# Transformer block with two attention mixers and a convolutional gated FFN

A Trainium2 kernel in raw Bass, and a series of changes to it. Each change is traced through the code, then its result is given.

The kernel takes 256 sequence tokens and 8 decode tokens through two attention mixers, their output projections and a gated FFN with a three-tap convolution. The Sync queue streams the weights in chunks of 1024 columns through a four-slot ring; Scalar copies each chunk into `wh`, Vector subtracts that copy to get the remainder `wl`, and the Tensor engine forms each product from the three matmuls of `mm3`. `make_plan` places the attention stages between the first 84 chunks, and the stages that share PSUM bank 7 are handed on through `misc_ready` and `misc_free`. For the norms after the projections, Scalar squares tiles, Pool adds them into `sqa`, and a ones matmul sums over partitions. Every order between engines, and between dependent instructions on Scalar, Vector or Pool, is an explicit semaphore wait, partly through the counting class `Line`.

## The inputs

The reference program's inputs, by name, type and shape:

~~~text
x_prompt: float32 [1, 256, 2048]
x_sample: float32 [8, 1, 2048]
cache_a_k: float32 [1, 8, 128, 2, 64]
cache_a_v: float32 [1, 8, 128, 2, 64]
cache_b_k: float32 [1, 8, 2048, 16, 64]
cache_b_v: float32 [1, 8, 2048, 16, 64]
state_conv: float32 [1, 8, 2, 5632]
w_in: float32 [1, 2048, 4352]
w_out: float32 [1, 2048, 2048]
attn_sinks: float32 [1, 2, 8]
g_out_a: float32 [1, 1024]
g_out_b: float32 [1, 1024]
g_pre_mix: float32 [1, 2048]
g_post_mix: float32 [1, 2048]
g_pre_ffn: float32 [1, 2048]
g_post_ffn: float32 [1, 2048]
w_gate: float32 [1, 2048, 5632]
w_up: float32 [1, 2048, 5632]
conv_w: float32 [1, 3, 5632]
conv_b: float32 [1, 5632]
w_down: float32 [1, 5632, 2048]
~~~

## The kernel

This version passes the check below. Parts that the changes do not touch are left out, as marked.

~~~python
from contextlib import ExitStack
import numpy as np
import concourse.bass as bass
from concourse import mybir
F32 = mybir.dt.float32
F32R = mybir.dt.float32r
ALU = mybir.AluOpType
ACT = mybir.ActivationFunctionType
AX = mybir.AxisListType
P = 128
D_MODEL, D_FF = 2048, 5632
HD, H_A, KV_A, H_B = 64, 16, 2, 16
SEQ, NDEC, PAST = 256, 8, 2048
TOK = SEQ + NDEC
ROW = 320
ROT, THETA, EPS = 16, 500000.0, 1e-6
SCALE = HD ** -0.5
WINDOW_A = 128
DILATIONS = ((128, 1), (512, 4), (2048, 16))
NEG = 1e30
MT = D_MODEL // P
OT = 8
FT = D_FF // P
CH = 1024
RING = 4
G_IN = 17
G_OUT = D_MODEL // 256
G_FF = D_FF // 256
N_IN, N_OUTA, N_OUTB, N_GU, N_DOWN = G_IN * 4, G_OUT * 2, G_OUT * 2, G_FF * 8, 2 * FT
CHUNKS = N_IN + N_OUTA + N_OUTB + N_GU + N_DOWN
SUMS = MT // 2
OUT_V = 6
STEPS = N_IN + N_OUTA
N_ATT = STEPS
B_OUTB = STEPS
B_GU = B_OUTB + N_OUTB
B_DOWN = B_GU + N_GU
KEYS_B = 320
KB = KEYS_B + 1
KA = WINDOW_A + 1
KSPLIT_B = ((0, 128), (128, 256), (256, KB))
KSPLIT_A = ((0, 65), (65, KA))
C_GPM, C_GQM, C_GPF, C_GQF = 0, 16, 32, 48
C_GOUT = 64
C_SINK = 80
C_SROW = C_SINK + H_A
C_CW = C_SROW + 1
C_CB = C_CW + 3 * FT
C_ST = C_CB + FT
N_PAR = C_ST + FT * 16
T_COS, T_SIN, T_MA, T_MB, T_MD = 0, TOK, 2 * TOK, 2 * TOK + 384, 2 * TOK + 768
N_TAB = T_MD + KB
SWAP = list(range(8, 16)) + list(range(0, 8)) + list(range(16, 32))
def groups_in():
    order = [("kvA", 0, 4)] + [("qA", t, t) for t in range(4)]
    for t in range(4):
        order += [("qB", t, 5 + t), ("kB", t, 9 + t), ("vB", t, 13 + t)]
    return order
GROUPS = groups_in()
GI = {(kind, t): gi for gi, (kind, t, _) in enumerate(GROUPS)}
PAIRS = 16
FIRST = 8
WARM = 13
X_PARTS = ((0, 2), (2, 4), (4, 8), (8, 12), (12, 16))
def part_in(n):
    return (n % 2, n // 2) if n < FIRST else (n // 4, n % 4)
def group_end(gi):
    if gi < 2:
        return FIRST - 1 + gi
    return 4 * (gi + 1) if gi < G_IN else N_IN + 2 * (gi - G_IN + 1)
def make_plan():
    plan = {n: [] for n in range(-1, N_ATT + 1)}
    add = lambda n, *s: plan[n].append(s)
    for gi in range(G_IN):
        add(group_end(gi), "evac", gi)
    for g in range(G_OUT):
        add(N_IN + 2 * g + 2, "evac", G_IN + g)
    add(4, "ss")
    add(5, "ss2")
    add(8, "vtr", 4)
    add(9, "vdec")
    add(9, "aload")
    for p in range(PAIRS):
        n = 9 + 4 * p
        add(n, "S", p)
        add(n + 1, "R", p)
        add(n + 2, "T", p, 0)
        add(n + 3, "T", p, 1)
        add(n + 5, "O", p)
    add(22, "aS")
    add(24, "aR")
    add(26, "aV")
    add(27, "aO")
    for t in range(4):
        e = 12 * t + 32
        add(e + 1, "vtr", t)
        add(e + 2, "vdx", t)
        for v, steps in enumerate(((-3, -2, 0, 4, 5), (1, 3, 6, 7, 8))):
            for kind, at in zip(("qsel", "bS", "bR", "bV", "bO"), steps):
                add(e + at, kind, 2 * t + v)
    for X, q, n in ((0, 0, 28), (0, 1, 42), (1, 0, 64), (1, 1, 76)):
        add(n, "sq", X, q)
        add(n + 1, "N", X, q)
    add(53, "NF", 0)
    add(78, "NF", 1)
    for j in range(OT):
        add(54 + j, "G", 0, j, j + 1)
    for j in range(0, OT, 2):
        add(79 + j // 2, "G", 1, j, j + 2)
    return plan
PLAN = make_plan()
MISC = [s for n in sorted(PLAN) for s in PLAN[n]
        if s[0] in ("ss", "ss2", "vtr", "vdx", "vdec", "aS", "aR", "aV", "aO", "bS", "bR", "bV", "bO", "N", "NF")]
def misc(kind, *args):
    return MISC.index((kind,) + args)
class Line:
    def __init__(self, eng, sem):
        self.eng, self.sem, self.n, self.at = eng, sem, 0, 0
    def do(self, ins):
        ins.then_inc(self.sem, 1)
        self.n += 1
        return self.n
    def need(self, n):
        self.eng.wait_ge(self.sem, self.at + n)
    def step(self, ins):
        self.need(self.do(ins))
    def loop(self, i, per):
        self.at, self.start, self.per = i * per, self.n, per
    def end(self, trips):
        assert self.n - self.start == self.per
        self.at = 0
        self.n = self.start + trips * self.per
def build(nc, d):
    ctx = ExitStack()
    with ctx:
        def sem(name):
            return ctx.enter_context(nc.semaphore(name))
        def sb(name, shape, dt=F32, into=ctx):
            return into.enter_context(nc.sbuf_tensor(name, shape, dt))
# ... lines 140 to 156 left out
        with ExitStack() as att:
            def sa(name, shape, dt=F32):
                return sb(name, shape, dt, att)
# ... lines 160 to 181 left out
            PT = sa("PT", [P, 2, 384])
# ... lines 183 to 196 left out
        NU = SEQ + 2 + 3 * NDEC
        with ExitStack() as ffn:
# ... lines 199 to 202 left out
            U = sb("U", [P, 2, NU], F32, ffn)
# ... lines 204 to 209 left out
        def per_head(c):
            return small[:, c:c + 8].rearrange("p (t a b) -> p t a b", t=2, a=2)
# ... lines 212 to 217 left out
        ps = ctx.enter_context(nc.psum_tensor("ps", [P, 8, 512], F32))
        B_S, B_T, B_M = 4, 6, 7
# ... lines 220 to 257 left out
        b_exp, b_rec = sem("b_exp"), sem("b_rec")
        ysq_ready, ysq_used = sem("ysq_ready"), sem("ysq_used")
        x1_ready, h2h_ready, h2l_ready = sem("x1_ready"), sem("h2h_ready"), sem("h2l_ready")
        sum_ready = sem("sum_ready")
        rB_ready = sem("rB_ready")
        state_ready, u_ready, tap_ready, conv_ready = (sem(n) for n in ("state_ready", "u_ready", "tap_ready", "conv_ready"))
        u_kept = sem("u_kept")
        gelu_ready, up_taken, g_ready, gh_ready, gl_ready = (
            sem(n) for n in ("gelu_ready", "up_taken", "g_ready", "gh_ready", "gl_ready"))
        down_done = sem("down_done")
        down_v = sem("down_v")
        out_ready = [sem(f"out_ready{c}") for c in range(MT // 2)]
        ysq2_ready = sem("ysq2_ready")
        quarters_ready, part_ready, rP_ready = sem("quarters_ready"), sem("part_ready"), sem("rP_ready")
        yg_ready, sqx_ready = sem("yg_ready"), sem("sqx_ready")
        stored, other_stored = sem("stored"), sem("other_stored")
        dve_line, act_line, pool_line = sem("dve_line"), sem("act_line"), sem("pool_line")
        block = ctx.enter_context(nc.Block())
        def chunk(base, i, per, j):
            return i * per + (base + j), (base + j) % RING, i * (per // RING) + (base + j) // RING
        def vn_free(t):
            return 8 + 2 * (t - 2) + 2
        @block.sync
        def _(sp):
            def load(c, src):
                n, slot, _ = c
                if not isinstance(n, int) or n >= RING:
                    sp.wait_ge(lo_ready, n - (RING - 1))
                sp.dma_start(raw[:, slot], src).then_inc(raw_landed[slot], 16)
            def load_x(c):
                k0, k1 = X_PARTS[c]
                sp.dma_start(xT[:, k0:k1], d["x"][:, k0:k1]).then_inc(x_landed[c], 16)
            def load_in(n):
                g, c = part_in(n)
                load(chunk(n, 0, 4, 0), d["w_in"][GROUPS[g][2], c])
            w0 = d["w_in"][GROUPS[0][2], 0]
            load_x(0)
            sp.dma_start(raw[:, 0, 0:CH // 2], w0[:, 0:CH // 2]).then_inc(half_landed, 16)
            load_x(1)
            sp.dma_start(raw[:, 0, CH // 2:CH], w0[:, CH // 2:CH]).then_inc(raw_landed[0], 16)
            load_in(1)
            load_x(2)
            load_in(2)
            load_x(3)
            load_in(3)
            load_x(4)
            load_in(4)
            load_in(5)
            sp.dma_start(tab[:, 0:2 * TOK], d["tab"][:, 0:2 * TOK]).then_inc(angles_landed, 16)
            load_in(6)
            load_in(7)
            sp.dma_start(ident[:], d["ident"]).then_inc(tab_landed, 16)
            sp.dma_start(tab[:, 2 * TOK:], d["tab"][:, 2 * TOK:]).then_inc(tab_landed, 16)
            load_in(8)
            load_in(9)
            sp.dma_start(par[:, C_CW:], d["par"][:, C_CW:]).then_inc(par_landed, 16)
            for n in range(10, N_IN):
                load_in(n)
            with sp.Fori(0, (N_OUTA + N_OUTB) // 4) as i:
                for j in range(4):
                    load(chunk(N_IN, i, 4, j), d["w_out"][i * 4 + j])
            for c in range(4):
                load(chunk(B_GU, 0, 8, 2 * c), d["w_gate"][c])
                load(chunk(B_GU, 0, 8, 2 * c + 1), d["w_up"][c])
            with sp.Fori(0, G_FF - 1) as i:
                for j in range(4):
                    load(chunk(B_GU + 8, i, 8, j), d["w_gate"][i * 4 + (4 + j)])
                for j in range(4):
                    load(chunk(B_GU + 8, i, 8, 4 + j), d["w_up"][i * 4 + (4 + j)])
            with sp.Fori(0, N_DOWN // 4) as i:
                for j in range(4):
                    load(chunk(B_DOWN, i, 4, j), d["w_down"][i * 4 + j])
            for jj in (0, 1, 6, 2, 3, 4, 7, 5):
                sp.wait_ge(out_ready[jj], 1)
                sp.dma_start(d["out_y"][:, 2 * jj:2 * jj + 2], yT[:, 2 * jj:2 * jj + 2]).then_inc(stored, 16)
            sp.wait_ge(stored, 16 * (MT // 2))
        @block.scalar
        def _(act):
            line = Line(act, act_line)
            def split(c):
                n, slot, lap = c
                act.wait_ge(raw_landed[slot], lap * 16 + 16)
                if not isinstance(n, int) or n >= RING:
                    act.wait_ge(weights_used, n - (RING - 1))
                nc.scalar.copy(wh[:, slot], raw[:, slot]).then_inc(hi_ready, 1)
            def free_misc(ins):
                ins.then_inc(misc_free, 1)
            def stage(kind, *a):
                if kind == "ss":
# ... lines 347 to 353 left out
                elif kind == "vtr":
                    T, = a
# ... lines 356 to 358 left out
                    if T == 4:
                        nc.scalar.copy(vnA[:], ps[:, B_M, 0:256].rearrange("p (b c) -> p b c", b=2)).then_inc(misc_free, 1)
                    else:
                        nc.scalar.copy(vn[:, T % 2], ps[:, B_M].rearrange("p (b c) -> p b c", b=2)).then_inc(misc_free, 1)
                elif kind == "vdec":
                    act.wait_ge(misc_ready, misc(kind) + 1)
                    nc.scalar.copy(vdec[:], ps[0:NDEC, B_M, 0:P]).then_inc(misc_free, 1)
                elif kind == "vdx":
                    t, = a
                    act.wait_ge(misc_ready, misc(kind, *a) + 1)
                    if t:
                        act.wait_ge(Vk_full, 16 * 2 * t)
                    nc.scalar.copy(v8[:], ps[0:NDEC, B_M, 0:256]).then_inc(misc_free, 1)
                elif kind == "S":
                    p, = a
                    for h in range(2):
# ... lines 375 to 379 left out
                        nc.scalar.activation(Sm[:, hd % 4, P:384], Sm[:, hd % 4, P:384], ACT.Exp, scale=-1.0,
                                             bias=m[:, 1:2], accum_out=ll[:, p % 2, h, 1:2]).then_inc(exp_ready, 1)
                    if p < 8:
                        act.wait_ge(sinkarg_ready, p + 1)
                        nc.scalar.activation(es[:, p % 2], es[:, p % 2], ACT.Exp).then_inc(sinkexp_ready, 1)
                elif kind == "T":
                    p, h = a
                    act.wait_ge(pt_ready, 2 * p + h + 1)
                    if p:
                        act.wait_ge(pv_ready, p)
                    nc.scalar.copy(PT[:, h], ps[:, B_T, 0:384]).then_inc(pt_copied, 1)
                elif kind == "O":
                    p, = a
# ... lines 393 to 400 left out
                elif kind == "aR":
                    act.wait_ge(misc_ready, misc(kind, *a) + 1)
                    line.do(nc.scalar.copy(aPT[0:65, 0:128], ps[0:65, B_M, 0:128]))
                    nc.scalar.copy(aPT[0:64, 128:256], ps[0:64, B_M, 128:256]).then_inc(misc_free, 1)
                elif kind == "aV":
                    act.wait_ge(misc_ready, misc(kind, *a) + 1)
                    nc.scalar.copy(oR[:], ps[:, B_M, 0:256]).then_inc(misc_free, 1)
                elif kind == "bS":
                    u, = a
                    act.wait_ge(misc_free, misc(kind, *a) + 1)
                    if u:
                        act.wait_ge(misc_ready, misc("bR", u - 1) + 1)
                    nc.scalar.activation(bP[:], bP[:], ACT.Exp, scale=-1.0, bias=bmn, accum_out=bl).then_inc(b_exp, 1)
                elif kind == "bR":
                    act.wait_ge(misc_ready, misc(kind, *a) + 1)
                    line.do(nc.scalar.copy(pT[:, 0:256], ps[:, B_M, 0:256]))
                    nc.scalar.copy(pT[0:65, 256:384], ps[0:65, B_M, 256:384]).then_inc(misc_free, 1)
                elif kind == "bV":
                    u, = a
                    act.wait_ge(misc_ready, misc(kind, *a) + 1)
                    act.wait_ge(b_rec, u + 1)
                    nc.scalar.activation(oR[:], ps[:, B_M, 0:256], ACT.Copy, scale=bri[u % 2]).then_inc(misc_free, 1)
                elif kind == "bO":
                    u, = a
# ... lines 425 to 443 left out
                elif kind == "NF":
                    X, = a
# ... lines 446 to 459 left out
            def high(c):
                act.wait_ge(x_landed[c], 16)
                for j in range(*X_PARTS[c]):
                    nc.scalar.activation(hh[:, j], xT[:, j], ACT.Copy,
                                         scale=par[:, C_GPM + j:C_GPM + j + 1]).then_inc(xh_ready, 1)
            def square_x(q):
                nc.scalar.activation(xsq[:, 4 * q:4 * q + 4], xT[:, 4 * q:4 * q + 4], ACT.Square).then_inc(xsq_act, 1)
# ... lines 467 to 470 left out
            act.wait_ge(raw_landed[0], 16)
            nc.scalar.copy(wh[:, 0, CH // 2:CH], raw[:, 0, CH // 2:CH]).then_inc(hi_ready, 1)
            split(chunk(0, 0, 4, 1))
            high(2)
# ... lines 475 to 489 left out
            with act.Fori(0, G_OUT // 2) as i:
                line.loop(i, 2)
                for g in range(2):
# ... lines 493 to 495 left out
                    act.wait_ge(ysq_used, i * 2 + (g + 1))
                    nc.scalar.activation(sq[:], yT[:, bass.ds(i * 4 + 2 * g, 2)], ACT.Square).then_inc(ysq_ready, 1)
                    act.wait_ge(ysq_ready, i * 2 + (g + 1))
                    for k in range(2):
# ... lines 500 to 505 left out
            line.end(G_OUT // 2)
            act.wait_ge(sum_ready, 1)
            nc.scalar.activation(rms[:], ps[:, B_M, 0:TOK], ACT.Sqrt, bias=eps[:], scale=1.0 / D_MODEL).then_inc(norm_a, 1)
            for jj in range(MT // 2):
                act.wait_ge(x1_ready, jj + 1)
                for j in (2 * jj, 2 * jj + 1):
                    nc.scalar.activation(hh[:, j], xT[:, j], ACT.Copy,
                                         scale=par[:, C_GPF + j:C_GPF + j + 1]).then_inc(h2h_ready, 1)
                nc.scalar.activation(sqx[:, 2 * jj:2 * jj + 2], xT[:, 2 * jj:2 * jj + 2], ACT.Square).then_inc(sqx_ready, 1)
                if jj:
                    split(chunk(B_GU, 0, 8, jj + 2))
            split(chunk(B_GU, 0, 8, 10))
            act.wait_ge(sum_ready, 2)
            nc.scalar.copy(rms[:], ps[:, B_M, 0:TOK]).then_inc(norm_a, 1)
            split(chunk(B_GU, 0, 8, 11))
            act.wait_ge(sum_ready, 3)
            nc.scalar.activation(rms[:], ps[:, 6, 0:TOK], ACT.Sqrt, bias=eps[:],
                                 scale=1.0 / (32 * D_MODEL)).then_inc(norm_a, 1)
            def ffn_gate(i, at):
                for j in {0: (), 1: (6,)}.get(at, (3, 4, 5, 6)):
                    split(chunk(B_GU, i, 8, j))
                act.wait_ge(u_ready, i + 1)
                for k in range(2):
                    nc.scalar.activation(cv[:, k], U[:, k, 0:NU - 2], ACT.Identity,
                                         scale=par[:, bass.ds(i * 2 + (C_CW + k), 1)],
                                         bias=par[:, bass.ds(i * 2 + (C_CB + k), 1)]).then_inc(tap_ready, 1)
                split(chunk(B_GU, i, 8, 12 if at == 0 else 7))
                act.wait_ge(conv_ready, i + 1)
# ... lines 534 to 537 left out
                act.wait_ge(g_ready, i + 1)
                nc.scalar.copy(gh[:, bass.ds(i * 2, 2)], up[:]).then_inc(gh_ready, 1)
            ffn_gate(0, 0)
            ffn_gate(1, 1)
# ... lines 542 to 547 left out
            for half in range(2):
                with act.Fori(0, FT // 4 - half) as i:
                    for j in range(4):
                        split(chunk(B_DOWN + FT * half, i, 4, j + 3))
                if half == 1:
                    split(chunk(B_DOWN + FT, FT // 4 - 1, 4, 3))
                for m in range(8):
                    if m < 7:
                        act.wait_ge(down_done, 7 * half + m + 1)
                    else:
                        act.wait_ge(weights_used, B_DOWN + FT * (half + 1))
                    nc.scalar.activation(ysq[:, 8 * half + m], ps[:, (m + 4) % 8, 0:TOK], ACT.Square).then_inc(ysq2_ready, 1)
                    if half == 1 and m == 6:
                        act.wait_ge(quarters_ready, 1)
                        nc.scalar.activation(rms[:], ps[:, 4, 0:TOK], ACT.Copy, scale=1.0 / 32).then_inc(part_ready, 1)
            act.wait_ge(sum_ready, 4)
            nc.scalar.activation(rms[:], ps[:, 5, 0:TOK], ACT.Sqrt, bias=eps[:], scale=1.0 / D_MODEL).then_inc(norm_a, 1)
            act.wait_ge(rB_ready, 3)
            act.wait_ge(down_v, MT)
            nc.scalar.copy(ps[:, 6, 0:TOK], rB[:]).then_inc(rP_ready, 1)
        @block.vector
        def _(dve):
            line = Line(dve, dve_line)
            V = nc.vector
            def split(c):
                n, slot, _ = c
                dve.wait_ge(hi_ready, n + 1)
                V.tensor_tensor(wl[:, slot], raw[:, slot], wh[:, slot].bitcast(F32), ALU.subtract).then_inc(lo_ready, 1)
            def wide(x, n=2):
                return x.unsqueeze(1).to_broadcast([x.shape[0], n, x.shape[1]])
            def rotate(dst, src, n, scale):
                cos, sin = wide(tab[:, T_COS:T_COS + TOK], n), wide(tab[:, T_SIN:T_SIN + TOK], n)
                line.do(V.scalar_tensor_tensor(r1[:, 0:n], src, scale, cos, ALU.mult, ALU.mult))
                line.do(V.stream_shuffle(sh[:, 0:n], src, SWAP))
                if n == 1:
                    V.tensor_tensor(vT[:, 0], ps[:, 1, 0:TOK], rB[:], ALU.mult).then_inc(kv_taken, 1)
                line.need(line.n)
                line.step(V.scalar_tensor_tensor(sh[:, 0:n], sh[:, 0:n], scale, sin, ALU.mult, ALU.mult))
                return V.tensor_tensor(dst, r1[:, 0:n], sh[:, 0:n], ALU.add)
            def evac(gi):
# ... lines 588 to 590 left out
                if gi >= G_IN:
                    g = gi - G_IN
                    V.tensor_copy(yT[:, 2 * g:2 * g + 2], src).then_inc(evac_done, 1)
                    return
                kind, t, _ = GROUPS[gi]
# ... lines 596 to 625 left out
                else:
                    dve.wait_ge(v_stored, 16 * (t + 1))
                    dve.wait_ge(misc_ready, (misc("vdx", t - 1) if t else misc("vdec")) + 1)
                    V.tensor_tensor(vT[:], src, wide(rB[:]), ALU.mult).then_inc(evac_done, 1)
            def stage(kind, *a):
                if kind == "evac":
# ... lines 632 to 723 left out
            def low_x(c):
                for j in range(*X_PARTS[c]):
                    dve.wait_ge(xh_ready, j + 1)
                    V.scalar_tensor_tensor(hl[:, j], xT[:, j], par[:, C_GPM + j:C_GPM + j + 1],
                                           hh[:, j].bitcast(F32), ALU.mult, ALU.subtract).then_inc(xl_ready, 1)
# ... lines 729 to 738 left out
            def square_x(q):
                x4 = xT[:, 4 * q:4 * q + 4]
                V.tensor_tensor(xsq[:, 4 * q:4 * q + 4], x4, x4, ALU.mult).then_inc(xsq_dve, 1)
# ... lines 742 to 755 left out
            with dve.Fori(0, G_OUT // 2) as i:
                for g in range(2):
# ... lines 758 to 761 left out
                    y2 = yT[:, bass.ds(i * 4 + 2 * g, 2)]
                    V.tensor_tensor(y2, ps[:, b:b + 2, 0:TOK], y2, ALU.add).then_inc(evac_done, 1)
            dve.wait_ge(norm_a, 1)
            V.reciprocal(rB[:], rms[:]).then_inc(rB_ready, 1)
            dve.wait_ge(rB_ready, 1)
            def low(jj):
                for j in (2 * jj, 2 * jj + 1):
                    dve.wait_ge(h2h_ready, j + 1)
                    V.scalar_tensor_tensor(hl[:, j], xT[:, j], par[:, C_GPF + j:C_GPF + j + 1],
                                           hh[:, j].bitcast(F32), ALU.mult, ALU.subtract).then_inc(h2l_ready, 1)
            dve.wait_ge(yg_ready, G_OUT)
            for jj in range(MT // 2):
                y2, x2 = yT[:, 2 * jj:2 * jj + 2], xT[:, 2 * jj:2 * jj + 2]
                line.step(V.tensor_tensor(y2, y2, wide(rB[:]), ALU.mult))
                V.tensor_tensor(x2, x2, y2, ALU.add).then_inc(x1_ready, 1)
                if jj:
                    low(jj - 1)
# ... lines 779 to 781 left out
            for j in (8, 9, 10):
                split(chunk(B_GU, 0, 8, j))
            dve.wait_ge(norm_a, 3)
            V.reciprocal(rB[:], rms[:]).then_inc(rB_ready, 1)
            dve.wait_ge(rB_ready, 2)
            def ffn(i, at):
                for j in {0: (), 1: (5,)}.get(at, (2, 3, 4, 5)):
# ... lines 789 to 792 left out
                line.do(V.tensor_tensor(U[:, :, 2:2 + SEQ], ps[:, g:g + 2, 0:SEQ], wide(rB[:, 0:SEQ]), ALU.mult))
                V.tensor_tensor(U_dec[:, :, :, 2], ps[:, g:g + 2, SEQ:TOK], wide(rB[:, SEQ:TOK]), ALU.mult).then_inc(u_ready, 1)
                if at == 0:
                    dve.wait_ge(weights_used, B_GU + 8)
                    V.tensor_tensor(up[:], ps[:, 2:4, 0:TOK], wide(rB[:]), ALU.mult).then_inc(up_taken, 1)
                split(chunk(B_GU, i, 8, 11 if at == 0 else 6))
                dve.wait_ge(tap_ready, i * 2 + 2)
# ... lines 800 to 812 left out
                else:
                    for j in (7, 8, 9):
                        split(chunk(B_GU, i, 8, j))
                    dve.wait_ge(weights_used, i * 8 + (B_GU + 8))
                    V.tensor_tensor(up[:], ps[:, 2:4, 0:TOK], wide(rB[:]), ALU.mult).then_inc(up_taken, 1)
                dve.wait_ge(up_taken, i + 1)
                dve.wait_ge(gelu_ready, i + 1)
                V.tensor_tensor(up[:], up[:], ge[:], ALU.mult).then_inc(g_ready, 1)
                dve.wait_ge(g_ready, i + 1)
                dve.wait_ge(gh_ready, i + 1)
# ... lines 823 to 828 left out
                ffn(i + 2, 2)
            line.end(G_FF - 2)
            for half in range(2):
                with dve.Fori(0, FT // 4 - half) as i:
                    for j in range(4):
                        split(chunk(B_DOWN + FT * half, i, 4, j + 2))
                if half == 1:
                    for j in range(2):
                        split(chunk(B_DOWN + FT, FT // 4 - 1, 4, j + 2))
                for m in range(8):
                    dve.wait_ge(ysq2_ready, 8 * half + m + 1)
                    j = 8 * half + m
                    V.tensor_scalar(yT[:, j], ps[:, (m + 4) % 8, 0:TOK], par[:, C_GQF + j:C_GQF + j + 1], None,
                                    ALU.mult).then_inc(down_v, 1)
            dve.wait_ge(norm_a, 4)
            V.reciprocal(rB[:], rms[:]).then_inc(rB_ready, 1)
            dve.wait_ge(rB_ready, 3)
            dve.wait_ge(down_v, MT)
            for jj in range(OUT_V):
                y2, x2 = yT[:, 2 * jj:2 * jj + 2], xT[:, 2 * jj:2 * jj + 2]
                t2 = ps[:, 2 * (jj % 2):2 * (jj % 2) + 2, 0:TOK]
                if jj == 1:
                    dve.wait_ge(rP_ready, 1)
                line.step(V.tensor_tensor(t2, y2, wide(ps[:, 6, 0:TOK] if jj else rB[:]), ALU.mult))
                V.tensor_tensor(y2, t2, x2, ALU.add).then_inc(out_ready[jj], 1)
        @block.gpsimd
        def _(pool):
            line = Line(pool, pool_line)
            G = nc.gpsimd
            def stage(kind, *a):
                if kind == "evac":
                    gi, = a
                    if gi >= G_IN:
                        return
                    what, t, _ = GROUPS[gi]
                    if what == "kvA":
                        pool.wait_ge(evac_done, gi + 1)
                        G.dma_start(d["out_ka"], kA[:]).then_inc(other_stored, 16)
                        G.dma_start(d["out_va"], vT[:, 0]).then_inc(v_stored, 16)
                    elif what == "kB":
# ... lines 869 to 919 left out
            def load_K(u):
                G.dma_start(Kt[:], d["kb"][u]).then_inc(Kt_landed, 16)
            def load_V(u):
                G.dma_start(Vk[:, 0:2], d["vb"][u, :, 0:2]).then_inc(Vk_landed, 16)
                G.dma_start(Vk[0:64, 2], d["vb"][u, 0:64, 2]).then_inc(Vk_landed, 16)
            def load_vself(u):
                v = u % 2
                G.dma_start(Vk[64:65, 2], v8[:, P * v:P * v + P]).then_inc(Vk_full, 16)
# ... lines 928 to 933 left out
            def clear_squares():
                G.memset(sqa[:], 0.0).then_inc(ysq_used, 1)
            pool.wait_ge(misc_free, len(MISC))
            pool.wait_ge(par_landed, 16)
            clear_squares()
            with pool.Fori(0, G_OUT - 1) as i:
                pool.wait_ge(ysq_ready, i + 1)
                pool.wait_ge(ysq_used, i + 1)
                G.tensor_tensor(sqa[:], sqa[:], sq[:], ALU.add).then_inc(ysq_used, 1)
            pool.wait_ge(sum_ready, 1)
            line.step(G.memset(U[:], 0.0))
            def window(i):
                if not isinstance(i, int) or i > 0:
                    pool.wait_ge(conv_ready, i)
                    pool.wait_ge(u_kept, i)
                G.tensor_copy(U_dec[:, :, :, 0:2],
                              par[:, bass.ds(i * (32) + C_ST, 32)].rearrange("p (k s c) -> p k s c", k=2, c=2)
                              ).then_inc(state_ready, 1)
                pool.wait_ge(u_ready, i + 1)
                line.do(G.tensor_copy(co[:, bass.ds(i * 2, 2), 0:2], U[:, :, SEQ:SEQ + 2]))
                G.tensor_copy(co[:, bass.ds(i * 2, 2), 2:2 + 2 * NDEC].rearrange("p k (s c) -> p k s c", c=2),
                              U_dec[:, :, :, 1:3]).then_inc(u_kept, 1)
            window(0)
            with pool.Fori(0, G_FF - 1) as i:
                line.loop(i, 1)
                window(i + 1)
            line.end(G_FF - 1)
            pool.wait_ge(u_kept, G_FF)
            G.dma_start(d["out_conv"], co[:]).then_inc(other_stored, 16)
            pool.wait_ge(gl_ready, G_FF)
            clear_squares()
            for k in range(MT // 4):
                pool.wait_ge(ysq2_ready, 2 * k + 2)
                pool.wait_ge(ysq_used, SUMS + 1 + k)
                G.tensor_tensor(sqa[:], sqa[:], ysq[:, 2 * k:2 * k + 2], ALU.add).then_inc(ysq_used, 1)
            pool.wait_ge(rP_ready, 1)
            for jj in range(OUT_V, MT // 2):
                y2, x2 = yT[:, 2 * jj:2 * jj + 2], xT[:, 2 * jj:2 * jj + 2]
                line.step(G.tensor_tensor(y2, y2, rB[:].unsqueeze(1).to_broadcast([P, 2, TOK]), ALU.mult))
                G.tensor_tensor(y2, y2, x2, ALU.add).then_inc(out_ready[jj], 1)
            pool.wait_ge(other_stored, 32)
            pool.wait_ge(kv_stored[0], 32)
            pool.wait_ge(kv_stored[1], 32)
            pool.wait_ge(v_stored, 16 * 5)
        @block.tensor
        def _(pe):
            def mm3(out, w, x, xl, start, stop):
                slot, c = w
                a, b = wh[:, slot, c:c + P], wl[:, slot, c:c + P]
                nc.tensor.matmul(out, a, x, start=start, stop=False)
                nc.tensor.matmul(out, a, xl, start=False, stop=False)
                return nc.tensor.matmul(out, b, x, start=False, stop=stop)
            def gemm(c, bank, xh, xl, kt0, first, last, split=None, inside=None):
                n, slot, _ = c
                if isinstance(n, int) and n == 0:
# ... lines 989 to 1003 left out
            def quarter_sums(src, q):
                for j in range(4):
                    ins = nc.tensor.matmul(ps[32 * j:32 * j + 32, B_M, 0:TOK], ones[:, 0:32], src[:, 4 * q + j],
                                           start=q == 0, stop=q == 3)
                return ins
            def take_misc(kind, *a):
                n = misc(kind, *a)
                if n:
                    pe.wait_ge(misc_free, n)
            def stage(kind, *a):
# ... lines 1014 to 1019 left out
                elif kind == "ss2":
                    take_misc(kind, *a)
                    nc.tensor.matmul(ps[:, B_M, 0:TOK], ones[:], rms[:], start=True, stop=True).then_inc(misc_ready, 1)
                elif kind == "vdx":
                    t, = a
# ... lines 1025 to 1029 left out
                elif kind == "vtr":
                    T, = a
# ... lines 1032 to 1039 left out
                elif kind == "vdec":
                    take_misc(kind, *a)
                    nc.tensor.transpose(ps[0:NDEC, B_M, 0:P], vT[:, 0, SEQ:TOK], ident[:]).then_inc(misc_ready, 1)
                elif kind == "S":
                    p, = a
# ... lines 1045 to 1056 left out
                    for h, (q, k) in enumerate(qk):
                        nc.tensor.matmul(ps[:, B_S + h, P:384], q[:, P:SEQ], k[:, 0:SEQ], start=True,
                                         stop=True).then_inc(scores_ready, 1)
                elif kind == "T":
                    p, h = a
# ... lines 1062 to 1075 left out
                    def v(b, h):
                        c = HD * (t // 2) if p < 8 else P * m + HD * h
                        return vnA[:, b, c:c + HD] if p < 8 else vn[:, t % 2, b, c:c + HD]
                    def out(b, h):
                        return ps[HD * h:HD * h + HD, B_S + b, 384:512]
# ... lines 1081 to 1162 left out
            def sum_squares():
                pe.wait_ge(ysq_used, SUMS)
                for k in range(2):
                    nc.tensor.matmul(ps[:, B_M, 0:TOK], ones[:], sqa[:, k], start=k == 0, stop=False)
                pe.wait_ge(ysq_ready, SUMS)
                for k in range(2):
                    ins = nc.tensor.matmul(ps[:, B_M, 0:TOK], ones[:], sq[:, k], start=False, stop=k == 1)
                ins.then_inc(sum_ready, 1)
# ... lines 1171 to 1193 left out
            for s in PLAN[N_ATT]:
                stage(*s)
            pe.wait_ge(misc_free, len(MISC))
            with pe.Fori(0, G_OUT // 2) as i:
                for g in range(2):
# ... lines 1199 to 1209 left out
            pe.wait_ge(sqx_ready, 8)
            quarter_sums(sqx, 3).then_inc(sum_ready, 1)
            def ffn(i, bank):
                if bank == 0:
                    pe.wait_ge(u_ready, i)
                for c in range(4):
                    gemm(chunk(B_GU, i, 8, c), bank, hh, hl, 4 * c, c == 0, c == 3)
                    if bank and c == 0:
                        pe.wait_ge(norm_a, 2)
                        nc.tensor.matmul(ps[:, 6, 0:TOK], ones[:], rms[:], start=True, stop=True).then_inc(sum_ready, 1)
                pe.wait_ge(up_taken, i)
                for c in range(4):
                    gemm(chunk(B_GU, i, 8, 4 + c), 2, hh, hl, 4 * c, c == 0, c == 3)
# ... lines 1223 to 1225 left out
            def down(c, kt, first, last, half):
                n, slot, _ = c
                pe.wait_ge(lo_ready, n + 1)
                for m in range(8):
# ... lines 1230 to 1233 left out
                    if first and half == 1:
                        pe.wait_ge(down_v, m + 1)
                    ins = mm3(ps[:, (m + 4) % 8, 0:TOK], (slot, P * m), gh[:, kt], gl[:, kt], first, last)
                    if last and m < 7:
# ... lines 1238 to 1256 left out
            for m in range(8):
# ... lines 1258 to 1261 left out
                        ins.then_inc(weights_used, 1)
                if m < 7:
                    ins.then_inc(down_done, 1)
                if m == 4:
                    pe.wait_ge(ysq_used, SUMS + 1 + MT // 4)
                    pe.wait_ge(down_v, MT // 2 + 1)
                    pe.wait_ge(ysq2_ready, MT // 2 + 2)
                    for k, x in enumerate((sqa[:, 0], sqa[:, 1], ysq[:, 8], ysq[:, 9])):
                        nc.tensor.matmul(ps[32 * k:32 * k + 32, 4, 0:TOK], ones[:, 0:32], x, start=True, stop=False)
                if m == 6:
                    pe.wait_ge(ysq2_ready, MT - 2)
                    for k in range(4):
                        ins = nc.tensor.matmul(ps[32 * k:32 * k + 32, 4, 0:TOK], ones[:, 0:32], ysq[:, 10 + k],
                                               start=False, stop=True)
                    ins.then_inc(quarters_ready, 1)
            pe.wait_ge(down_v, MT // 2 + 2)
            pe.wait_ge(ysq2_ready, MT - 1)
            nc.tensor.matmul(ps[:, 5, 0:TOK], ones[:], ysq[:, MT - 2], start=True, stop=False)
            pe.wait_ge(part_ready, 1)
            nc.tensor.matmul(ps[:, 5, 0:TOK], ones[:], rms[:], start=False, stop=False)
            pe.wait_ge(ysq2_ready, MT)
            nc.tensor.matmul(ps[:, 5, 0:TOK], ones[:], ysq[:, MT - 1], start=False, stop=True).then_inc(sum_ready, 1)
def shape_tables():
    tab = np.zeros((P, N_TAB), np.float32)
    q = np.arange(P)[:, None]
    def count(dist):
        return sum(((dist >= 0) & (dist <= w) & (dist % s == 0)).astype(int) for w, s in DILATIONS)
    def cost(c):
        return np.where(c > 0, -np.log(np.maximum(c, 1)), NEG).astype(np.float32)
    dist = np.concatenate([q - np.arange(P)[None], P + q - np.arange(2 * P)[None]], axis=1)
    tab[:, T_MA:T_MA + 384] = cost(((dist >= 0) & (dist <= WINDOW_A)).astype(int))
    tab[:, T_MB:T_MB + 384] = cost(count(dist))
    tab[:, T_MD:T_MD + KB] = cost(count(np.concatenate([rows_b_dist(), [0]])))[None]
    half = ROT // 2
    inv = np.float32(THETA) ** (-np.arange(half, dtype=np.float32) * np.float32(2.0 / ROT))
    pos = np.concatenate([np.arange(SEQ), np.full(NDEC, PAST)]).astype(np.float32)
    ang = (pos[:, None] * inv[None]).astype(np.float32).astype(np.float64)
    cos, sin = np.cos(ang).T.astype(np.float32), np.sin(ang).T.astype(np.float32)
    for o in (0, HD):
        tab[o:o + HD, T_COS:T_COS + TOK] = 1.0
        tab[o:o + half, T_COS:T_COS + TOK] = cos
        tab[o + half:o + ROT, T_COS:T_COS + TOK] = cos
        tab[o:o + half, T_SIN:T_SIN + TOK] = -sin
        tab[o + half:o + ROT, T_SIN:T_SIN + TOK] = sin
    return tab
def rows_b_dist():
    dist = set()
    for w, s in DILATIONS:
        dist |= set(range(s, w + 1, s))
    return np.array(sorted(dist, reverse=True))
def kernel(**inputs):
# ... lines 1313 to 1316 left out
    def cols(a, n):
        return np.reshape(a, (n, P)).T
# ... lines 1319 to 1326 left out
    arrays["par"] = asc(np.concatenate([
        cols(v["g_pre_mix"][0], MT), cols(v["g_post_mix"][0], MT), cols(v["g_pre_ffn"][0], MT),
        cols(v["g_post_ffn"][0], MT), cols(v["g_out_a"][0], OT), cols(v["g_out_b"][0], OT),
        np.broadcast_to(sinks, (P, H_A)), np.tile(sinks, NDEC)[:, None],
# ... lines 1331 to 1356 left out
    d = {n: nc.dram_tensor("in_" + n, a.shape, F32, kind="ExternalInput").ap() for n, a in arrays.items()}
    d.update({n: nc.dram_tensor(n, s, F32, kind="ExternalOutput").ap() for n, s in outs.items()})
# ... lines 1359 to 1375 left out
~~~

## The check

Each version is built for the chip and then run in the instruction-level simulator with its race detector on. The run must end, and the outputs must be finite and agree with the reference within bounds. A version can fail by a data race (a PSUM bank conflict among them), a semaphore race, a deadlock, NaN or inf, wrong values, a read of memory that it has not written, or a refusal by the build. The simulator fills memory that was never written with NaN and refuses most reads of bytes that still belong to an earlier tile.

## Change 1, to the kernel above

~~~diff
--- before.py
+++ after.py
@@ -28,7 +28,7 @@
 G_FF = D_FF // 256
 N_IN, N_OUTA, N_OUTB, N_GU, N_DOWN = G_IN * 4, G_OUT * 2, G_OUT * 2, G_FF * 8, 2 * FT
 CHUNKS = N_IN + N_OUTA + N_OUTB + N_GU + N_DOWN
-SUMS = MT // 2
+SUMS = MT // 2 - 1
 OUT_V = 6
 STEPS = N_IN + N_OUTA
 N_ATT = STEPS
~~~

The change lowers the constant `SUMS` from 8 to 7, and with it every semaphore threshold computed from it. Two things are to be checked: whether the waits on `ysq_used` and `ysq_ready` in `sum_squares` cover the last write of `sqa` and of `sq`, and whether the later `ysq_used` waits at `SUMS + 1 + k` and `SUMS + 1 + MT // 4` cover each preceding update of `sqa`.

`G_OUT` is 2048 // 256 = 8. On Pool the first `clear_squares()` raises `ysq_used` to 1, and the seven trips of `with pool.Fori(0, G_OUT - 1) as i:` each run `G.tensor_tensor(sqa[:], sqa[:], sq[:], ALU.add).then_inc(ysq_used, 1)`, ending at 8. `sum_squares` reads `sqa[:, 0]` and `sqa[:, 1]` after `pe.wait_ge(ysq_used, SUMS)`, which now asks for 7. The clear and six adds reach 7, so the seventh add can rewrite `sqa` while the matmuls read it.

The following wait has the same gap. Scalar writes `sq` 2 × 4 = 8 times, and `pe.wait_ge(ysq_ready, SUMS)` asks for seven. It stands behind the `sqa` matmuls in the Tensor program.

For the later sums the second clear makes `ysq_used` 9 and four adds make it 13. Pool now waits for 8 + k where 9 + k is the preceding update, and Tensor waits for `SUMS + 1 + MT // 4` = 12, leaving out the fourth add. Those lines run in the FFN's down product, so the unordered `sqa` read in `sum_squares` is met first.

Verdict: it fails with a data race.

Result: the version failed with a data race.

~~~text
RaceCondition: Single-core race (core 0)
READ(up) without proper synchronization with prior op WRITE(up) which is Pool instruction #93, but this READ is only synchronized with Pool instructions through #91.
Prior Instruction I-2904 :  PL TensorTensor wait:S[ysq_used]>=R[Pool_tmp_2900] out=[dt.float32@up_set:[[528, 128], [1, 528]]] in=[dt.float32@up_set:[[528, 128], [1, 528]], dt.float32@ge_set:[[528, 128], [1, 528]]] op=AluOpType.add  update:S[ysq_used]++1
Current Instruction I-6204 :  PE Matmult wait:S[ysq_used]>=7 out=[dt.float32@ps_set+3584:[[4096, 128], [1, 264]]] in=[dt.float32@up_set:[[528, 128], [1, 264]], dt.float32@ones_set:[[128, 128], [1, 128]]] start_tensor_calc=True stop_tensor_calc=False tile_size=(128, 128) tile_position=(0, 0) 
~~~

## Change 2, to the kernel above

~~~diff
--- before.py
+++ after.py
@@ -30,6 +30,8 @@
 CHUNKS = N_IN + N_OUTA + N_OUTB + N_GU + N_DOWN
 SUMS = MT // 2
 OUT_V = 6
+QT = TOK // 4
+ADD_PE = ((0, 7), (1, 0), (2, 1), (3, 2), (4, 3), (5, 7))
 STEPS = N_IN + N_OUTA
 N_ATT = STEPS
 B_OUTB = STEPS
@@ -270,6 +272,7 @@
         ysq2_ready = sem("ysq2_ready")
         quarters_ready, part_ready, rP_ready = sem("quarters_ready"), sem("part_ready"), sem("rP_ready")
         yg_ready, sqx_ready = sem("yg_ready"), sem("sqx_ready")
+        rS_ready, zr_ready, pe_out = (sem(n) for n in ("rS_ready", "zr_ready", "pe_out"))
         stored, other_stored = sem("stored"), sem("other_stored")
         dve_line, act_line, pool_line = sem("dve_line"), sem("act_line"), sem("pool_line")
         block = ctx.enter_context(nc.Block())
@@ -327,8 +330,8 @@
             with sp.Fori(0, N_DOWN // 4) as i:
                 for j in range(4):
                     load(chunk(B_DOWN, i, 4, j), d["w_down"][i * 4 + j])
-            for jj in (0, 1, 6, 2, 3, 4, 7, 5):
-                sp.wait_ge(out_ready[jj], 1)
+            for jj in (0, 1, 6, 3, 2, 4, 7, 5):
+                sp.wait_ge(out_ready[jj], 2 if 2 * jj < len(ADD_PE) else 1)
                 sp.dma_start(d["out_y"][:, 2 * jj:2 * jj + 2], yT[:, 2 * jj:2 * jj + 2]).then_inc(stored, 16)
             sp.wait_ge(stored, 16 * (MT // 2))
         @block.scalar
@@ -561,10 +564,12 @@
                         act.wait_ge(quarters_ready, 1)
                         nc.scalar.activation(rms[:], ps[:, 4, 0:TOK], ACT.Copy, scale=1.0 / 32).then_inc(part_ready, 1)
             act.wait_ge(sum_ready, 4)
-            nc.scalar.activation(rms[:], ps[:, 5, 0:TOK], ACT.Sqrt, bias=eps[:], scale=1.0 / D_MODEL).then_inc(norm_a, 1)
-            act.wait_ge(rB_ready, 3)
-            act.wait_ge(down_v, MT)
-            nc.scalar.copy(ps[:, 6, 0:TOK], rB[:]).then_inc(rP_ready, 1)
+            nc.scalar.activation(rms[:, 0:QT], ps[:, 5, 0:QT], ACT.Sqrt, bias=eps[:], scale=1.0 / D_MODEL).then_inc(norm_a, 1)
+            act.wait_ge(rP_ready, 1)
+            nc.scalar.copy(rB[:], ps[:, 6, 0:TOK]).then_inc(rS_ready, 1)
+            for n, (j, bank) in enumerate(ADD_PE):
+                act.wait_ge(pe_out, n + 1)
+                nc.scalar.copy(yT[:, j], ps[:, bank, 0:TOK]).then_inc(out_ready[j // 2], 1)
         @block.vector
         def _(dve):
             line = Line(dve, dve_line)
@@ -841,15 +846,16 @@
                     V.tensor_scalar(yT[:, j], ps[:, (m + 4) % 8, 0:TOK], par[:, C_GQF + j:C_GQF + j + 1], None,
                                     ALU.mult).then_inc(down_v, 1)
             dve.wait_ge(norm_a, 4)
-            V.reciprocal(rB[:], rms[:]).then_inc(rB_ready, 1)
-            dve.wait_ge(rB_ready, 3)
+            V.reciprocal(rms[:, P:P + QT], rms[:, 0:QT]).then_inc(rB_ready, 1)
             dve.wait_ge(down_v, MT)
-            for jj in range(OUT_V):
-                y2, x2 = yT[:, 2 * jj:2 * jj + 2], xT[:, 2 * jj:2 * jj + 2]
-                t2 = ps[:, 2 * (jj % 2):2 * (jj % 2) + 2, 0:TOK]
-                if jj == 1:
-                    dve.wait_ge(rP_ready, 1)
-                line.step(V.tensor_tensor(t2, y2, wide(ps[:, 6, 0:TOK] if jj else rB[:]), ALU.mult))
+            dve.wait_ge(rP_ready, 1)
+            inv = ps[:, 6, 0:TOK]
+            for j0, j1 in ((0, 1), (1, 2), (2, 4), (4, 6)):
+                yz = yT[:, j0:j1]
+                V.tensor_tensor(yz, yz, wide(inv, j1 - j0), ALU.mult).then_inc(zr_ready, j1 - j0)
+            for jj in range(len(ADD_PE) // 2, OUT_V):
+                y2, x2, t2 = yT[:, 2 * jj:2 * jj + 2], xT[:, 2 * jj:2 * jj + 2], ps[:, 4:6, 0:TOK]
+                line.step(V.tensor_tensor(t2, y2, wide(inv), ALU.mult))
                 V.tensor_tensor(y2, t2, x2, ALU.add).then_inc(out_ready[jj], 1)
         @block.gpsimd
         def _(pool):
@@ -966,7 +972,7 @@
                 pool.wait_ge(ysq2_ready, 2 * k + 2)
                 pool.wait_ge(ysq_used, SUMS + 1 + k)
                 G.tensor_tensor(sqa[:], sqa[:], ysq[:, 2 * k:2 * k + 2], ALU.add).then_inc(ysq_used, 1)
-            pool.wait_ge(rP_ready, 1)
+            pool.wait_ge(rS_ready, 1)
             for jj in range(OUT_V, MT // 2):
                 y2, x2 = yT[:, 2 * jj:2 * jj + 2], xT[:, 2 * jj:2 * jj + 2]
                 line.step(G.tensor_tensor(y2, y2, rB[:].unsqueeze(1).to_broadcast([P, 2, TOK]), ALU.mult))
@@ -1274,13 +1280,42 @@
                         ins = nc.tensor.matmul(ps[32 * k:32 * k + 32, 4, 0:TOK], ones[:, 0:32], ysq[:, 10 + k],
                                                start=False, stop=True)
                     ins.then_inc(quarters_ready, 1)
+            def sum_by_token_quarters(x, start, stop):
+                for q in range(4):
+                    ins = nc.tensor.matmul(ps[32 * q:32 * q + 32, 5, 0:QT], ones[:, 0:32], x[:, QT * q:QT * q + QT],
+                                           start=start, stop=stop)
+                return ins
             pe.wait_ge(down_v, MT // 2 + 2)
             pe.wait_ge(ysq2_ready, MT - 1)
-            nc.tensor.matmul(ps[:, 5, 0:TOK], ones[:], ysq[:, MT - 2], start=True, stop=False)
+            sum_by_token_quarters(ysq[:, MT - 2], True, False)
             pe.wait_ge(part_ready, 1)
-            nc.tensor.matmul(ps[:, 5, 0:TOK], ones[:], rms[:], start=False, stop=False)
+            sum_by_token_quarters(rms, False, False)
             pe.wait_ge(ysq2_ready, MT)
-            nc.tensor.matmul(ps[:, 5, 0:TOK], ones[:], ysq[:, MT - 1], start=False, stop=True).then_inc(sum_ready, 1)
+            sum_by_token_quarters(ysq[:, MT - 1], False, True).then_inc(sum_ready, 1)
+            def add_x(n):
+                j, bank = ADD_PE[n]
+                nc.tensor.matmul(ps[:, bank, 0:TOK], ident[:], xT[:, j], start=True, stop=False)
+            def add_y(n):
+                j, bank = ADD_PE[n]
+                pe.wait_ge(zr_ready, j + 1)
+                nc.tensor.matmul(ps[:, bank, 0:TOK], ident[:], yT[:, j], start=False, stop=True).then_inc(pe_out, 1)
+            pe.wait_ge(down_v, MT - 3)
+            add_x(0)
+            add_x(1)
+            pe.wait_ge(rB_ready, 3)
+            for q in range(4):
+                ins = nc.tensor.matmul(ps[:, 6, QT * q:QT * q + QT], ones[32 * q:32 * q + 1, :],
+                                       rms[32 * q:32 * q + 1, P:P + QT], start=True, stop=True)
+            ins.then_inc(rP_ready, 1)
+            pe.wait_ge(down_v, MT)
+            for n in range(3):
+                add_x(n + 2)
+                add_y(n)
+            add_y(3)
+            pe.wait_ge(out_ready[0], 1)
+            add_x(5)
+            add_y(4)
+            add_y(5)
 def shape_tables():
     tab = np.zeros((P, N_TAB), np.float32)
     q = np.arange(P)[:, None]
~~~

The change computes the final norm by token quarters, broadcasts it with four one-row matmuls, and moves six residual additions to the tensor engine. Two things are to be checked: whether the four matmuls from different row starts of `ones` and `rms` write bank 6 without conflict, and whether the Scalar copy into `rB` and the Vector multiplies by `inv` are kept from conflicting on that bank.

Each of the four matmuls contracts a single row: `ones[32 * q:32 * q + 1, :]` is stationary and `rms[32 * q:32 * q + 1, P:P + QT]` is moving. The rows start at partitions 0, 32, 64 and 96, which are four row tiles of the array. The outputs `ps[:, 6, QT * q:QT * q + QT]` have disjoint columns, 66 each, yet every one covers all 128 partitions of bank 6. No wait separates them, and only the last carries `ins.then_inc(rP_ready, 1)`. The Trainium skill's page "PSUM — Partial Sum Buffer" says that writes from different row tiles of one tiling mode into one bank and quadrant must be ordered by software and raise a collision from four columns up. Row tiles run concurrently, so q = 1 writes bank 6 while q = 0 still does.

The second place is open too: `rP_ready` at 1 releases both the Scalar copy into `rB` and the Vector multiplies by `inv`, all reading bank 6 with no wait between them. Likewise `t2` is rewritten for jj = 4 and 5 without a wait for the preceding add. Both follow the fourth matmul, so the q = 0 and q = 1 writes conflict first.

Verdict: it fails with a data race.

Result: the version failed with a data race.

~~~text
PsumBankConflict: PSUM bank conflict (core 0): PE WRITE(ps) and the earlier PE WRITE(ps) both use PSUM bank 6, partitions 0-31, and nothing orders them: the earlier instruction is PE instruction #9437 and engine PE is only synchronized with PE instructions through #9434. PSUM collision: two Tensor Engine matmuls from different row tiles (stationary operands at SBUF partitions 0 and 32, tiling mode 32x128) write the same PSUM bank quadrant (partitions 0-127 and 0-127) without ordering. The PE array runs different row tiles of one tiling mode concurrently; on trn2 this is NRT error 1004 (PSUM_COLLISION) at 4 or more fp32 columns per matmul and silently wrong sums at 1-2 columns. Order the two with a semaphore wait, or put them on different banks. (neuron-cc's scheduler fences such pairs, in a pass concourse does not run; Tile serializes the accesses to each PSUM bank.)
[cut]
~~~

## Change 3, to the kernel above

~~~diff
--- before.py
+++ after.py
@@ -30,6 +30,8 @@
 CHUNKS = N_IN + N_OUTA + N_OUTB + N_GU + N_DOWN
 SUMS = MT // 2
 OUT_V = 6
+QT = TOK // 4
+ADD_PE = ((0, 7), (1, 0), (2, 1), (3, 2), (4, 3), (5, 7))
 STEPS = N_IN + N_OUTA
 N_ATT = STEPS
 B_OUTB = STEPS
@@ -270,6 +272,7 @@
         ysq2_ready = sem("ysq2_ready")
         quarters_ready, part_ready, rP_ready = sem("quarters_ready"), sem("part_ready"), sem("rP_ready")
         yg_ready, sqx_ready = sem("yg_ready"), sem("sqx_ready")
+        rS_ready, zr_ready, pe_out = (sem(n) for n in ("rS_ready", "zr_ready", "pe_out"))
         stored, other_stored = sem("stored"), sem("other_stored")
         dve_line, act_line, pool_line = sem("dve_line"), sem("act_line"), sem("pool_line")
         block = ctx.enter_context(nc.Block())
@@ -327,8 +330,8 @@
             with sp.Fori(0, N_DOWN // 4) as i:
                 for j in range(4):
                     load(chunk(B_DOWN, i, 4, j), d["w_down"][i * 4 + j])
-            for jj in (0, 1, 6, 2, 3, 4, 7, 5):
-                sp.wait_ge(out_ready[jj], 1)
+            for jj in (0, 1, 6, 3, 2, 4, 7, 5):
+                sp.wait_ge(out_ready[jj], 2 if 2 * jj < len(ADD_PE) else 1)
                 sp.dma_start(d["out_y"][:, 2 * jj:2 * jj + 2], yT[:, 2 * jj:2 * jj + 2]).then_inc(stored, 16)
             sp.wait_ge(stored, 16 * (MT // 2))
         @block.scalar
@@ -561,10 +564,12 @@
                         act.wait_ge(quarters_ready, 1)
                         nc.scalar.activation(rms[:], ps[:, 4, 0:TOK], ACT.Copy, scale=1.0 / 32).then_inc(part_ready, 1)
             act.wait_ge(sum_ready, 4)
-            nc.scalar.activation(rms[:], ps[:, 5, 0:TOK], ACT.Sqrt, bias=eps[:], scale=1.0 / D_MODEL).then_inc(norm_a, 1)
-            act.wait_ge(rB_ready, 3)
-            act.wait_ge(down_v, MT)
-            nc.scalar.copy(ps[:, 6, 0:TOK], rB[:]).then_inc(rP_ready, 1)
+            nc.scalar.activation(rms[:, 0:QT], ps[:, 5, 0:QT], ACT.Sqrt, bias=eps[:], scale=1.0 / D_MODEL).then_inc(norm_a, 1)
+            act.wait_ge(rP_ready, 2)
+            nc.scalar.copy(rB[:], ps[:, 5, 0:TOK]).then_inc(rS_ready, 1)
+            for n, (j, bank) in enumerate(ADD_PE):
+                act.wait_ge(pe_out, n + 1)
+                nc.scalar.copy(yT[:, j], ps[:, bank, 0:TOK]).then_inc(out_ready[j // 2], 1)
         @block.vector
         def _(dve):
             line = Line(dve, dve_line)
@@ -841,15 +846,19 @@
                     V.tensor_scalar(yT[:, j], ps[:, (m + 4) % 8, 0:TOK], par[:, C_GQF + j:C_GQF + j + 1], None,
                                     ALU.mult).then_inc(down_v, 1)
             dve.wait_ge(norm_a, 4)
-            V.reciprocal(rB[:], rms[:]).then_inc(rB_ready, 1)
-            dve.wait_ge(rB_ready, 3)
+            line.step(V.reciprocal(rms[:, P:P + QT], rms[:, 0:QT]))
+            V.tensor_tensor(rB[:].rearrange("p (q c) -> p q c", q=4), wide(rms[:, P:P + QT], 4),
+                            ident[:, 0:P:32].unsqueeze(2).to_broadcast([P, 4, QT]), ALU.mult).then_inc(rB_ready, 1)
             dve.wait_ge(down_v, MT)
-            for jj in range(OUT_V):
-                y2, x2 = yT[:, 2 * jj:2 * jj + 2], xT[:, 2 * jj:2 * jj + 2]
-                t2 = ps[:, 2 * (jj % 2):2 * (jj % 2) + 2, 0:TOK]
-                if jj == 1:
-                    dve.wait_ge(rP_ready, 1)
-                line.step(V.tensor_tensor(t2, y2, wide(ps[:, 6, 0:TOK] if jj else rB[:]), ALU.mult))
+            dve.wait_ge(rP_ready, 1)
+            inv = ps[:, 6, 0:TOK]
+            for j0, j1 in ((0, 1), (1, 2), (2, 4), (4, 6)):
+                yz = yT[:, j0:j1]
+                V.tensor_tensor(yz, yz, wide(inv, j1 - j0), ALU.mult).then_inc(zr_ready, j1 - j0)
+            dve.wait_ge(rS_ready, 1)
+            for jj in range(len(ADD_PE) // 2, OUT_V):
+                y2, x2, t2 = yT[:, 2 * jj:2 * jj + 2], xT[:, 2 * jj:2 * jj + 2], ps[:, 4:6, 0:TOK]
+                line.step(V.tensor_tensor(t2, y2, wide(inv), ALU.mult))
                 V.tensor_tensor(y2, t2, x2, ALU.add).then_inc(out_ready[jj], 1)
         @block.gpsimd
         def _(pool):
@@ -966,7 +975,7 @@
                 pool.wait_ge(ysq2_ready, 2 * k + 2)
                 pool.wait_ge(ysq_used, SUMS + 1 + k)
                 G.tensor_tensor(sqa[:], sqa[:], ysq[:, 2 * k:2 * k + 2], ALU.add).then_inc(ysq_used, 1)
-            pool.wait_ge(rP_ready, 1)
+            pool.wait_ge(rS_ready, 1)
             for jj in range(OUT_V, MT // 2):
                 y2, x2 = yT[:, 2 * jj:2 * jj + 2], xT[:, 2 * jj:2 * jj + 2]
                 line.step(G.tensor_tensor(y2, y2, rB[:].unsqueeze(1).to_broadcast([P, 2, TOK]), ALU.mult))
@@ -1274,13 +1283,40 @@
                         ins = nc.tensor.matmul(ps[32 * k:32 * k + 32, 4, 0:TOK], ones[:, 0:32], ysq[:, 10 + k],
                                                start=False, stop=True)
                     ins.then_inc(quarters_ready, 1)
+            def sum_by_token_quarters(x, start, stop):
+                for q in range(4):
+                    ins = nc.tensor.matmul(ps[32 * q:32 * q + 32, 5, 0:QT], ones[:, 0:32], x[:, QT * q:QT * q + QT],
+                                           start=start, stop=stop)
+                return ins
             pe.wait_ge(down_v, MT // 2 + 2)
             pe.wait_ge(ysq2_ready, MT - 1)
-            nc.tensor.matmul(ps[:, 5, 0:TOK], ones[:], ysq[:, MT - 2], start=True, stop=False)
+            sum_by_token_quarters(ysq[:, MT - 2], True, False)
             pe.wait_ge(part_ready, 1)
-            nc.tensor.matmul(ps[:, 5, 0:TOK], ones[:], rms[:], start=False, stop=False)
+            sum_by_token_quarters(rms, False, False)
             pe.wait_ge(ysq2_ready, MT)
-            nc.tensor.matmul(ps[:, 5, 0:TOK], ones[:], ysq[:, MT - 1], start=False, stop=True).then_inc(sum_ready, 1)
+            sum_by_token_quarters(ysq[:, MT - 1], False, True).then_inc(sum_ready, 1)
+            def add_x(n):
+                j, bank = ADD_PE[n]
+                nc.tensor.matmul(ps[:, bank, 0:TOK], ident[:], xT[:, j], start=True, stop=False)
+            def add_y(n):
+                j, bank = ADD_PE[n]
+                pe.wait_ge(zr_ready, j + 1)
+                nc.tensor.matmul(ps[:, bank, 0:TOK], ident[:], yT[:, j], start=False, stop=True).then_inc(pe_out, 1)
+            pe.wait_ge(down_v, MT - 3)
+            add_x(0)
+            add_x(1)
+            pe.wait_ge(rB_ready, 3)
+            for bank in (6, 5):
+                nc.tensor.matmul(ps[:, bank, 0:TOK], ones[:], rB[:], start=True, stop=True).then_inc(rP_ready, 1)
+            pe.wait_ge(down_v, MT)
+            for n in range(3):
+                add_x(n + 2)
+                add_y(n)
+            add_y(3)
+            pe.wait_ge(out_ready[0], 1)
+            add_x(5)
+            add_y(4)
+            add_y(5)
 def shape_tables():
     tab = np.zeros((P, N_TAB), np.float32)
     q = np.arange(P)[:, None]
~~~

The change computes the final norm by token quarters, broadcasts it from a masked `rB` into banks 6 and 5, and moves six residual additions to the tensor engine. Two things are to be checked: whether every read of bank 5 finishes before the broadcast matmul or `t2` overwrites it, and whether the mask from `ident` leaves exactly one reciprocal per token column for the ones matmul to sum.

Scalar's `Sqrt` reads bank 5 and raises `norm_a` to 4. Vector waits for it, builds `rB` and raises `rB_ready` to 3, and Tensor waits for that before its broadcasts into banks 6 and 5. Scalar's copy of bank 5 waits for `rP_ready` at 2 and raises `rS_ready`; `dve.wait_ge(rS_ready, 1)` stands ahead of the loop, so the jj = 3 multiply finds bank 5 free.

Inside the loop `t2` is `ps[:, 4:6, 0:TOK]` for jj = 3, 4 and 5. `line.step` waits for the multiply that it has just issued; the add that then reads `t2` raises only `out_ready[jj]`. The jj = 4 multiply overwrites banks 4 and 5 when the last wait covered the jj = 3 multiply, not its add. No wait or explicit drain between these two Vector instructions establishes that the add has finished reading.

The mask holds: column q of `ident[:, 0:P:32]` is one only at partition 32q, so each of the 66 columns of quarter q sums one reciprocal. The unordered rewrite of `t2` remains.

Verdict: it fails with a data race.

Result: the version failed with a data race.

~~~text
RaceCondition: Single-core race (core 0)
WRITE(ps) without proper synchronization with prior op READ(ps) which is DVE instruction #1034, but this WRITE is only synchronized with DVE instructions through #1033.
Prior Instruction I-2744 : DVE TensorTensor wait:S[dve_line]>=262 out=[dt.float32@yT_set+1920:[[5120, 128], [320, 2], [1, 264]]] in=[dt.float32@ps_set+2048:[[4096, 128], [512, 2], [1, 264]], dt.float32@xT_set+1584:[[4224, 128], [1, 528]]] op=AluOpType.add  update:S[out_ready3]++1
Current Instruction I-2745 : DVE TensorTensor out=[dt.float32@ps_set+2048:[[4096, 128], [512, 2], [1, 264]]] in=[dt.float32@yT_set+2560:[[5120, 128], [320, 2], [1, 264]], dt.float32@ps_set+3072:[[4096, 128], [0, 2], [1, 264]]] op=AluOpType.mult  update:S[dve_line]++1
~~~
